# A change to a kernel

A Trainium2 kernel in raw Bass. Each change is traced through the code before it is run; then its result is given, and at the end why.

## The inputs

From the reference program:

~~~python
D_MODEL = 1024
BATCH = 1
SEQ = 512
DEPTH = 1
DEC_BATCH = 8
DEC_SEQ = 1
PAST_LEN = 4096
PAGE_SIZE = 128
HEAD_DIM = 64
W_MIX = D_MODEL
W_ATT = W_MIX // 2
W_MLSTM = W_MIX - W_ATT
H_ATT = W_ATT // HEAD_DIM
H_MLSTM = W_MLSTM // HEAD_DIM
DILATIONS = ((128, 1), (512, 4), (2048, 16))
MAX_WINDOW = 2048
ATT_BLOCK = 128
ROPE_THETA = 10000.0
CONV_W = 4
MLSTM_CHUNK = 64
PEER_HEADS = 8
PEER_NKEYS = 128
PEER_EXPERTS = PEER_NKEYS * PEER_NKEYS
PEER_DKEY = 256
PEER_TOPK = 16
PEER_BLOCK = 256
PROJ_SIZES = (W_ATT, W_ATT, W_ATT, 2 * W_MLSTM, W_MLSTM, 2 * H_MLSTM, W_MLSTM)
PROJ = sum(PROJ_SIZES)
EPS = 1e-6
NEG = -1e30
kernel_name = 'hymba_dilated_mlstm_peer_step'
_drawn_inputs = setup_inputs
def setup_inputs(seed: int = 0) -> dict:
    key = jax.random.key(seed)
    ks = jax.random.split(key, 24)
    f32 = jnp.float32
    def nrm(k, shape, scale):
        return scale * jax.random.normal(k, shape, f32)
    wb = min(MAX_WINDOW, PAST_LEN)
    forget_bias = jnp.linspace(3.0, 6.0, H_MLSTM, dtype=f32)
    b_gates = jnp.concatenate([nrm(ks[8], (DEPTH, H_MLSTM), 0.1),
                               forget_bias[None, :] + nrm(ks[9], (DEPTH, H_MLSTM), 0.1)], axis=-1)
    return {
        'x_prompt': nrm(ks[0], (BATCH, SEQ, D_MODEL), 1.0),
        'x_sample': nrm(ks[1], (DEC_BATCH, DEC_SEQ, D_MODEL), 1.0),
        'cache_attn_k': nrm(ks[2], (DEPTH, DEC_BATCH, wb, H_ATT, HEAD_DIM), 1.0),
        'cache_attn_v': nrm(ks[3], (DEPTH, DEC_BATCH, wb, H_ATT, HEAD_DIM), 1.0),
        'state_mlstm_C': nrm(ks[4], (DEPTH, DEC_BATCH, H_MLSTM, HEAD_DIM, HEAD_DIM), 0.1),
        'state_mlstm_n': nrm(ks[5], (DEPTH, DEC_BATCH, H_MLSTM, HEAD_DIM), 0.1),
        'state_mlstm_m': nrm(ks[6], (DEPTH, DEC_BATCH, H_MLSTM), 0.5),
        'state_mlstm_conv': nrm(ks[7], (DEPTH, DEC_BATCH, CONV_W - 1, 2 * W_MLSTM), 1.0),
        'norm1_g': 1.0 + nrm(ks[10], (DEPTH, D_MODEL), 0.02),
        'w_in': nrm(ks[11], (DEPTH, D_MODEL, PROJ), D_MODEL ** -0.5),
        'att_qnorm_g': 1.0 + nrm(ks[12], (DEPTH, HEAD_DIM), 0.02),
        'att_knorm_g': 1.0 + nrm(ks[13], (DEPTH, HEAD_DIM), 0.02),
        'b_gates': b_gates,
        'mlstm_conv_w': nrm(ks[14], (DEPTH, CONV_W, 2 * W_MLSTM), CONV_W ** -0.5),
        'mlstm_conv_b': nrm(ks[15], (DEPTH, 2 * W_MLSTM), 0.02),
        'mlstm_norm_g': 1.0 + nrm(ks[16], (DEPTH, W_MLSTM), 0.02),
        'w_out': nrm(ks[17], (DEPTH, W_MIX, D_MODEL), W_MIX ** -0.5),
        'norm2_g': 1.0 + nrm(ks[18], (DEPTH, D_MODEL), 0.02),
        'peer_w_query': nrm(ks[19], (DEPTH, D_MODEL, PEER_HEADS * PEER_DKEY), D_MODEL ** -0.5),
        'peer_qnorm_g': 1.0 + nrm(ks[20], (DEPTH, PEER_DKEY), 0.02),
        'peer_subkeys': nrm(ks[21], (DEPTH, PEER_HEADS, 2, PEER_NKEYS, PEER_DKEY // 2), (PEER_DKEY // 2) ** -0.5),
        'peer_u': nrm(ks[22], (DEPTH, PEER_EXPERTS, D_MODEL), D_MODEL ** -0.5),
        'peer_v': nrm(ks[23], (DEPTH, PEER_EXPERTS, D_MODEL), PEER_HEADS ** -0.5),
    }
def setup_inputs(seed=0):
    import zlib
    import numpy as np
    out = dict(_drawn_inputs(seed))
    spreads = {}
    factors = {'att_qnorm_g': 7.507,
     'att_knorm_g': 2.824,
     'mlstm_norm_g': 2.905,
     'norm2_g': 3.147,
     'peer_qnorm_g': 3.573}
    for name, (base, spread) in spreads.items():
        noise = np.random.default_rng([zlib.crc32(name.encode()), seed]).standard_normal(out[name].shape)
        drawn = base * np.exp(spread * noise) if base else spread * noise
        out[name] = jnp.asarray(drawn.astype(out[name].dtype))
    for name, factor in factors.items():
        out[name] = (out[name] * factor).astype(out[name].dtype)
    return out
~~~

## The kernel

This version passes the check below. Parts that the changes do not touch are left out, as marked.

~~~python
import math
import concourse.bass as bass
from concourse import mybir
F32 = mybir.dt.float32
BF16 = mybir.dt.bfloat16
U32 = mybir.dt.uint32
ALU = mybir.AluOpType
ACT = mybir.ActivationFunctionType
AX = mybir.AxisListType
P = 128
D = 1024
KT = D // P
SEQ = 512
DB = 8
NT = SEQ + DB
HALF = NT // 2
NPT = SEQ // P
NTT = NPT + 1
H = 8
DH = 64
WID = H * DH
CW = 4
TOPK = 16
NKEYS = 128
EPS = 1e-6
NEG = -1e30
LOWEST = -3.0e38
# ... lines 28 to 32 left out
GATED = SEQ - P
EXTRA = 8
DENSE = GATED - EXTRA
NBLK = GATED // TB
QUADS = TB // 4
# ... lines 38 to 41 left out
NSC = 16
TROWS = 10
# ... lines 44 to 49 left out
KEPT = EXTRA + P + DB
# ... lines 51 to 59 left out
COLT = 32
# ... lines 61 to 79 left out
    return P if i < NPT else DB
def queries_before(h):
# ... lines 82 to 96 stand in the diff
    u += [("mo", 0), ("sS",), ("mo", 1), ("sP",), ("mo", 2), ("mo", 3), ("S", *att[0]), ("S", *att[1])]
    for n in range(0, len(att), 2):
# ... lines 99 to 109 stand in the diff
        for g, a in queries_before(h):
            u += [("wq", 2 * g + a, f) for f in range(2)]
# ... lines 112 to 118 left out
def trunk_and_peer(nc, I, O):
# ... lines 120 to 129 left out
    def claim(eng, key):
        n = place[key]
        if n >= RING:
            eng.wait_ge(free[n % RING], n // RING)
        return bank[n % RING]
    def made(ins, key):
        ins.then_inc(full[place[key] % RING], 1)
    def arrived(eng, key):
        n = place[key]
        eng.wait_ge(full[n % RING], n // RING + 1)
        return bank[n % RING]
    def release(ins, key):
        ins.then_inc(free[place[key] % RING], 1)
    def emptied(eng, key):
        n = place[key]
        eng.wait_ge(free[n % RING], n // RING + 1)
    base = (nc.sbuf_base + 63) // 64 * 64
    def put(name, shape, dt, off):
        return nc.alloc_sbuf_tensor_at(name, shape, dt, offset=off)
    HT = KT * NT * 4
    a0 = base
    xT = put("xT", [P, KT, NT], F32, a0)
# ... lines 152 to 159 stand in the diff
    s_lists = put("s_lists", [DB * H, 3, TOPK], F32, c0 + 4352)
    s_vrow, s_arow, s_gate = s_lists[:, 0, :].bitcast(U32), s_lists[:, 1, :].bitcast(U32), s_lists[:, 2, :]
    s_tmp = put("s_tmp", [DB * H, 2, TOPK], F32, c0 + 4672)
# ... lines 163 to 166 left out
    t_dots, t_wts = [put(n, [P, TSLOTS], F32, c0 + 4928 + 4 * TSLOTS * (3 + k)) for k, n in enumerate(["t_dots", "t_wts"])]
    t_who = put("t_who", [P, 1], F32, c0 + 4928 + 20 * TSLOTS)
    xsel = put("xsel", [P, EXTRA], F32, c0 + 8064)
# ... lines 170 to 175 stand in the diff
    Pd = put("Pd", [DB, H], F32, c0 + 7712)
    k0 = c0 + 4 * NT * 4
    const = put("const", [P, C_END], F32, k0)
    par = put("par", [P, P_END], F32, k0 + C_END * 4)
    s_acc = put("s_acc", [P, D], F32, k0 + (C_END + P_END) * 4)
    ones = put("ones", [P, P], F32, k0 + (C_END + P_END + 1024) * 4)
# ... lines 182 to 187 stand in the diff
    column = const[:, C_COL:C_END].rearrange("p (b c) -> p b c", c=DB)
    maskt = const[:, C_MASK:C_MASK + SEQ]
# ... lines 190 to 199 left out
    nM = [put(f"nM{h}", [P, SEQ], F32, B0 + 8320 + 2048 * h if h < 4 else hs0 + 2048 * (h - 4)) for h in range(H)]
    C0 = B0 + HT
    sqT = put("sqT", [P, KT, NT], F32, C0)
    mqkT = put("mqkT", [P, KT, NT], F32, C0)
    hraw = put("hraw", [P, NTT, WID], F32, C0)
    ht = put("ht", [P, WID], F32, C0 + 12288)
# ... lines 206 to 211 left out
    qkT = put("qkT", [P, KT, NT], F32, D0)
    mixM = put("mixM", [P, 4, NT], F32, D0 + HT // 2)
    E0 = D0 + HT
# ... lines 215 to 219 left out
    ktok = put("ktok", [P, NPT, WID], F32, E0 + 10240)
    dm = [put(f"dm{b}", [P, NPT, P], F32, at) for b, at in enumerate((C0 + 10240, E0 + 18432))]
    F0 = E0 + 20480
    zv = put("zv", [P, NTT, WID], F32, F0)
    Cst = put("Cst", [DH + 1, H, DH], F32, F0 + 4096)
    sgo = put("sgo", [P, NTT, WID], F32, F0 + 10240)
    skT = put("skT", [P, 2 * H, P], F32, F0 + 10240)
    mv1 = put("mv1", [P, NTT, H, DH + 1], F32, F0 + 20480)
    G0 = F0 + 20480 + 10400
    Sb = [put(f"Sb{b}", [P, SEQ], F32, G0 + 2048 * b) for b in range(3)]
    Pb = [put(f"Pb{b}", [P, SEQ], F32, G0 + 6144 + 2048 * b) for b in range(3)]
    PTb = [put(f"PTb{b}", [P, NPT, P], F32, G0 + 12288 + 2048 * b) for b in range(3)]
    negmask = put("negmask", [P, SEQ], F32, G0 + 18432)
    rt = put("rt", [P, WID], F32, G0 + 12288)
# ... lines 234 to 243 stand in the diff
    sml = put("sml", [P, 512], F32, G0 + 16384)
    rstd2 = put("rstd2", [P, NT], F32, G0)
    W0 = G0 + 20480
# ... lines 247 to 250 left out
    X0 = W0 + 32768
    wg = put("wg", [P, KT, 16], F32, X0)
# ... lines 253 to 259 stand in the diff
    CI = [put(f"CI{b}", [P, TOPK], U32, E0 + 768 + 64 * b) for b in range(2)]
    abu = put("abu", [P, 2, TOPK], U32, E0 + 896)
# ... lines 262 to 317 left out
    ybank = [pa[:, m, :] for m in range(KT)]
    d_qk = nc.dram_tensor("d_qk", (2, DB, WID), F32).ap()
# ... lines 320 to 325 stand in the diff
    d_gate = nc.dram_tensor("d_gate", (NBLK, P, NKEYS, TB), F32).ap()
    d_act = nc.dram_tensor("d_act", (NG, P, GC, GATED), F32).ap()
    d_w = nc.dram_tensor("d_w", (NG, P, 2 * GC * GATED), BF16).ap()
    d_acts = nc.dram_tensor("d_acts", (NKEYS * P * KEPT, 1), F32).ap()
# ... lines 330 to 336 left out
    dve, act_o, pool_o = sems("dve_order act_order pool_order")
    ones_set, sq_done, h_done, head_squares, ax_done, ln_done, lf_done, m_done, enm_done = sems(
        "ones_set sq_done h_done head_squares ax_done ln_done lf_done m_done enm_done")
    conv_done, silu_done, kscaled, conv_out = sems("conv_done silu_done kscaled conv_out")
    rope_done, new_done, kp_out, vp_out, m_out = sems("rope_done new_done kp_out vp_out m_out")
    att_exp, att_inv, att_pv, att_out = sems(
        "att_exp att_inverse att_pv att_out")
    ml_diag, ml_exp, ml_wk, ml_norm = sems("ml_diag ml_exp ml_wk ml_norm")
    q_in = [sem(f"query_row_in{b}") for b in range(3)]
    n_in = [sem(f"row_maxima_in{half}") for half in range(2)]
    wa_made, wa_added = sems("attention_out_made attention_out_added")
    scr_g, scr_qk, scr_v = sems("scr_g scr_qk scr_v")
    sml_in, ss_in, h4_in, c_in = sems("sml_in ss_in h4_in c_in")
# ... lines 350 to 372 left out
    GAINS = NPT
# ... lines 374 to 379 left out
        def __call__(self, ins, signal=None):
# ... lines 381 to 384 left out
        def release(self, ins, key):
            release(ins, key)
            emptied(self.eng, key)
    ATT = [(i, h) for i in range(NPT) for h in range(H)]
    UNITS = [(h, i, P) for h in range(H) for i in range(NPT)] + [(H, NPT, DB * H)]
    TILE = [(P, H * TOPK)] * NPT + [(DB * H, TOPK)]
# ... lines 391 to 404 left out
    with nc.allow_non_contiguous_dma(reason="a few hundred small elements of the decode batch"), block as blk:
        @blk.sync
        def _(sp):
# ... lines 408 to 431 left out
            def load_query(b):
                sp.dma_start(qrow[b % 3][:, :], d_q[b].partition_broadcast(P)).then_inc(q_in[b % 3], 16)
# ... lines 434 to 437 left out
            sp.wait_ge(conv_done, 8)
            sp.wait_ge(conv_out, CONV_OUT)
# ... lines 440 to 446 stand in the diff
                load_cache(m)
                if m == 5:
                    load_weights(6)
            sp.wait_ge(ms_made, 1)
            sp.dma_start(d_h, sml[:, 170:202]).then_inc(par_in, 16)
# ... lines 452 to 458 left out
            sp.wait_ge(n_in[0], 64)
            for n in range(7, len(WGROUPS)):
                load_weights(n)
                if n == 9:
                    sp.dma_start(skT[:, :, :], I["sk"]).then_inc(const_in, 16)
# ... lines 464 to 467 left out
            def store_activations(g):
                sp.wait_ge(a_gelu, GC * (g + 1))
                if g < EARLY:
                    sp.dma_start(d_act[g], act_f[g % 2][:, :, 0:GATED]).then_inc(a_stored[g % 2], 16)
                kept = d_acts[GC * P * KEPT * g:GC * P * KEPT * (g + 1), :].rearrange("(c p b) o -> p c (b o)", p=P, b=KEPT)
                sp.dma_start(kept, act_f[g % 2][:, :, DENSE:NT]).then_inc(as_stored[g % 2], 16)
# ... lines 474 to 556 left out
        def _(pool):
# ... lines 558 to 563 left out
            pool.dma_start(O["convs"][:, :, 2, :], mqkT[:, :, SEQ:NT]).then_inc(conv_out, 16)
            pool.dma_start(O["convp"], mqkT[:, :, SEQ - 3:SEQ]).then_inc(conv_out, 16)
            pool.wait_ge(lf_done, 1)
            pool.dma_start(d_g[0].rearrange("b h -> h b"), ig[:, SEQ:NT]).then_inc(scr_g, 16)
            pool.dma_start(d_g[1].rearrange("b h -> h b"), lf[:, SEQ:NT]).then_inc(scr_g, 16)
            pool.wait_ge(m_done, 1)
            pool.dma_start(O["mp"], mrow[:, SEQ - 1:SEQ]).then_inc(m_out, 16)
            pool.wait_ge(h_done, KT)
            pool.dma_start(Cs[:, :, :], I["C0"]).then_inc(c_in, 16)
# ... lines 573 to 585 stand in the diff
            pool.dma_start(d_new, st[0:DB, 184:192]).then_inc(scr_v, 16)
            pool.wait_ge(scr_g, 32)
# ... lines 588 to 609 left out
            pool.dma_start(O["ks"], zk[0:DB, NPT, :]).then_inc(kp_out, 16)
# ... lines 611 to 617 left out
            for i in range(GAINS):
                emptied(pool, ("mo", i))
                pool.tensor_tensor(sgo[:, i, :], sgo[:, i, :], par[:, P_GM:P_GM + WID], ALU.mult).then_inc(pool_o, 1)
            def load_maxima(h):
                pool.dma_start(nM[h][:, :], d_n[h].partition_broadcast(P)).then_inc(n_in[h // 4], 16)
            def diagonal(h):
                pool.wait_ge(n_in[h // 4], 64)
                if h >= 2:
# ... lines 626 to 651 stand in the diff
                pool.wait_ge(sq2_done, m + 1)
                if m > 1:
                    pool.wait_ge(pool_o, GAINS + m - 1)
                pool.tensor_tensor(sq2sum[:, :], sq2sum[:, :] if m > 1 else sq2T[:, 0, :], sq2T[:, m, :], ALU.add
                                   ).then_inc(pool_o, 1)
# ... lines 657 to 662 left out
            for u, (h, i, r) in enumerate(UNITS):
                P4 = lambda x: x.then_inc(pool_o, 1)
                pool.wait_ge(one_hot, u + 1)
                P4(pool.tensor_copy(ixf[0:r, :, :], ixs[u % 4][0:r, :, :]))
                pool.wait_ge(pool_o, SQUARES + 5 * u + 1)
                P4(pool.tensor_tensor(picked[0:r], eq[u % 2][0:r], ixf[0:r, :, :].unsqueeze(3).to_broadcast(
                    [r, 2, TOPK, TOPK]), ALU.mult))
                for n, (src, dst) in enumerate(((picked, fold8), (fold8, fold4), (fold4, fold2))):
                    w = 8 >> n
                    pool.wait_ge(pool_o, SQUARES + 5 * u + 2 + n)
                    P4(pool.tensor_tensor(dst[0:r], src[0:r, :, 0:w, :], src[0:r, :, w:2 * w, :], ALU.add))
                pool.wait_ge(pool_o, SQUARES + 5 * u + 5)
# ... lines 675 to 680 left out
            for half in range(HALVES):
                for h in range(H):
                    at = EXTRA * (H * half + h)
# ... lines 684 to 712 left out
        def _(act):
            A = act.activation
            def copy(key, dst, src):
                release(A(dst, src, ACT.Copy), key)
            act.wait_ge(par_in, 16)
            for k in range(KT):
                act.wait_ge(x_in[k // 2], 16)
                A(hT[:, k, :], xT[:, k, :], ACT.Copy, scale=par[:, P_G1 + k:P_G1 + k + 1]).then_inc(h_done, 1)
            act.wait_ge(ax_done, 1)
            A(lfm[:, :], ax[:, :], ACT.Exp, scale=-1.0).then_inc(act_o, 1)
            act.wait_ge(act_o, 1)
            A(lfm[:, :], lfm[:, :], ACT.Ln, bias=1.0).then_inc(ln_done, 1)
# ... lines 725 to 733 left out
            for c in range(8):
                act.wait_ge(conv_done, c + 1)
# ... lines 736 to 741 stand in the diff
                release(A(zv[:, i, :], bk[:, :], ACT.Copy, scale=token_rms[:, i:i + 1]), ("v", i))
            def mlstm_v(i):
                bk = arrived(act, ("mv", i))
                release(A(mv1[:, i, :, 0:DH], bk[:, :].rearrange("p (h d) -> p h d", h=H), ACT.Copy,
                          scale=token_rms[:, i:i + 1]), ("mv", i))
# ... lines 747 to 752 left out
            release(A(mv1[0:DB, NPT, :, 0:DH], bk[COLT:COLT + DB, :].rearrange("p (h d) -> p h d", h=H), ACT.Copy,
                      scale=token_rms[0:DB, NPT:NTT]), ("vm8",))
            act.wait_ge(conv_out, CONV_OUT)
# ... lines 756 to 765 stand in the diff
                release(A(kT[:, :, i * P:(i + 1) * P], bk[:, :].rearrange("p (c t) -> p c t", c=4), ACT.Copy), ("kT", i))
            for i in range(NPT):
# ... lines 768 to 770 left out
            A(sml[:, 166:169], sml[:, 163:166], ACT.Exp).then_inc(ms_exp, 1)
            output_gate(0)
            act.wait_ge(s_neg, 1)
            A(SS[:, :], SS[:, :], ACT.Exp, bias=st[0:64, 141:142], accum_out=st[0:64, 142:143]).then_inc(s_exp, 1)
            for i in range(1, NPT):
                output_gate(i)
            def attended(i):
                act.wait_ge(att_pv, H // 2 * (i + 1))
                if i == 0:
# ... lines 780 to 805 stand in the diff
                A(Pb[n % 3][:, 0:(i + 1) * P], Sb[n % 3][:, 0:(i + 1) * P], ACT.Exp, scale=-1.0,
                  bias=st[:, 312 + n % 3:313 + n % 3],
                  accum_out=st[:, 20 + n % 16:21 + n % 16]).then_inc(att_exp, 1)
                if h == 3 and i >= 1:
                    attended(i - 1)
                if n - 2 in TURNED:
                    key = TURNED[n - 2]
                    bk = arrived(act, key)
                    if key[0] == "kt":
# ... lines 815 to 849 stand in the diff
                copy(("mM", i), mixM[:, :, i * P:i * P + r],
                     bk[:, 0:4 * r].rearrange("p (c t) -> p c t", c=4))
# ... lines 852 to 889 left out
            def evacuate(q):
# ... lines 891 to 894 left out
                at = 4 * (q % QUADS)
# ... lines 896 to 956 left out
        def _(v):
            do = Ordered(v, dve)
            tt, ts, stt = v.tensor_tensor, v.tensor_scalar, v.scalar_tensor_tensor
# ... lines 960 to 989 left out
            for n, dst in enumerate((ig, fx)):
                for f in range(2):
                    at = COLT * (2 * n + f)
                    t = slice(f * HALF, (f + 1) * HALF)
                    ins = tt(dst[:, t], bk[at:at + H, 0:HALF], rstd[at:at + H, t], ALU.mult)
# ... lines 995 to 1001 left out
            def decay_scans():
                v.wait_ge(ln_done, 1)
                do(tt(lf[:, :], fx[:, :], lfm[:, :], ALU.subtract), lf_done)
                do(v.tensor_tensor_scan(cumB[:, 0:SEQ], ones_row[:, :], lf[:, 0:SEQ], 0.0, ALU.mult, ALU.add))
                do(tt(arow[:, :], ig[:, 0:SEQ], cumB[:, 0:SEQ], ALU.subtract))
# ... lines 1007 to 1012 stand in the diff
                      par[:, P_CW:P_CW + 32].rearrange("p (c w) -> p c w", w=4)[:, :, j:j + 1].to_broadcast([P, KT, DB]),
# ... lines 1014 to 1138 left out
            def inverse_sum(n):
                v.wait_ge(att_exp, n + 1)
                v.reciprocal(st[:, 36 + n % 4:37 + n % 4], st[:, 20 + n % 16:21 + n % 16]).then_inc(att_inv, 1)
            def inverse_diagonal(n):
# ... lines 1143 to 1145 left out
                tt(inv_sum[n % 4][:, :], ident, st[:, 36 + n % 4:37 + n % 4].to_broadcast([P, P]), ALU.mult).then_inc(att_inv, 1)
# ... lines 1147 to 1150 left out
            for n, (i, h) in enumerate(ATT):
# ... lines 1152 to 1163 left out
                if n == 3 * DB + 1:
                    v.wait_ge(v_used, DB)
                    for g in range(3):
# ... lines 1167 to 1222 stand in the diff
            do(ts(nv, nv, 1.0 / DH, EPS, ALU.mult, ALU.add))
            add_attention_out(KT - 2, [1])
            inv_sqrt(ny, nv, na)
            for i in range(NTT):
                r = rows(i)
                h3 = hraw[0:r, i, :].rearrange("p (h d) -> p h d", h=H)
                ins = tt(h3, h3, ny[0:r, i * H:(i + 1) * H].unsqueeze(2).to_broadcast([r, H, DH]), ALU.mult)
                if i < NPT:
                    ins.then_inc(ml_norm, 1)
                else:
                    do(ins)
                    tt(hraw[0:r, i, :], hraw[0:r, i, :], sgo[0:r, i, :], ALU.mult).then_inc(ml_norm, 1)
# ... lines 1235 to 1265 left out
            at = {}
# ... lines 1267 to 1579 left out
        def _(pe):
            def product(dst, pairs, key=None, each=None):
                for n, (l, r) in enumerate(pairs):
                    if each:
                        pe.wait_ge(each, n + 1)
                    mm = pe.matmul(dst, l, r, start=(n == 0), stop=(n == len(pairs) - 1))
                if key:
                    made(mm, key)
                return mm
            def turn(dst, src, n):
                return pe.transpose(dst, src, ident[0:n, 0:n])
# ... lines 1591 to 1601 left out
            for k in range(KT):
                pe.wait_ge(h_done, k + 1)
                for n in range(2):
                    for f in range(2):
                        at = COLT * (2 * n + f)
# ... lines 1607 to 1641 left out
            pe.wait_ge(kscaled, 4)
            for n, key in enumerate((("sq",), ("sk",))):
                bk = claim(pe, key)
# ... lines 1645 to 1650 stand in the diff
                    pe.wait_ge(rope_done, 2 * NTT)
                for g, z in (("qT", zq), ("kT", zk)):
# ... lines 1653 to 1668 left out
            def decode_values(b):
                pe.wait_ge(v_weighted, b + 1)
                w = weights_arrived(pe, "mo")
                pe.matmul(dacc[3 * COLT:3 * COLT + DB, :], hT[:, b, SEQ:NT], w[:, b, :], start=(b == 0), stop=(b == DB - 1),
                          skip_group_check=True)
# ... lines 1674 to 1682 left out
            def scores(n):
                for i, h in ATT[n:n + 2]:
                    bk = claim(pe, ("S", i, h))
                    ps = slice(64 * (h % 2), 64 * (h % 2) + 64)
                    product(bk[:, 0:(i + 1) * P], [(qT[ps, i, h // 2, :], kT[ps, h // 2, 0:(i + 1) * P])],
                            ("S", i, h))
            def values(n):
# ... lines 1690 to 1692 left out
                if h == 0 and i >= 2:
                    pe.wait_ge(att_out, i - 1)
# ... lines 1695 to 1699 left out
            def turned(key):
                bk = claim(pe, key)
# ... lines 1702 to 1712 stand in the diff
                        mm = turn(bk[:, c * DB:(c + 1) * DB], dtok[:, c * P:(c + 1) * P], DB)
                made(mm, key)
# ... lines 1715 to 1723 left out
            for n, (i, h) in enumerate(ATT):
# ... lines 1725 to 1733 left out
                if n % 2 == 0 and n >= 2:
                    values(n - 2)
# ... lines 1736 to 1752 stand in the diff
                    if m >= 1:
# ... lines 1754 to 1792 stand in the diff
                pe.wait_ge(ml_norm, i + 1)
                for c in range(4):
# ... lines 1795 to 1931 left out
    for at, fn in ((C_COS, np.cos), (C_SIN, np.sin)):
# ... lines 1933 to 1941 left out
def kernel(x_prompt, x_sample, cache_attn_k, cache_attn_v, state_mlstm_C, state_mlstm_n, state_mlstm_m,
# ... lines 1943 to 1948 left out
    A = np.ascontiguousarray
# ... lines 1950 to 1954 left out
    at = dict(q=0, k=WID, v=2 * WID, mqk0=3 * WID, mqk1=4 * WID, mv=5 * WID, mo=6 * WID + 16)
# ... lines 1956 to 1977 left out
    ins = dict(
        const=const, par=par, sel=sel,
        xT=A(by_part(x_all.T)),
        wg=A(by_part(w[:, 6 * WID:6 * WID + 16])),
        w=A(np.stack([by_part(g) for g in groups])),
        cst=A(np.asarray(state_mlstm_conv)[0].reshape(DB, 3, KT, P).transpose(3, 2, 1, 0)),
        ck=A(np.asarray(cache_attn_k)[0].reshape(DB, NCACHE, WID)),
        cv=A(np.asarray(cache_attn_v)[0].reshape(DB, NCACHE, WID)),
        C0=A(np.asarray(state_mlstm_C)[0].reshape(P, 32, DH)),
        sk=A(np.asarray(peer_subkeys)[0].reshape(2 * H, NKEYS, P).transpose(2, 0, 1)),
# ... lines 1988 to 2012 left out
~~~

## The check

Each version is built for the chip and then run in the instruction-level simulator with its race detector on. The run must end, and the outputs must be finite and agree with the reference within bounds. A version can fail by a data race, a semaphore race, a deadlock, NaN or inf, wrong values, a read of memory that it has not written, or a refusal by the build. The simulator fills memory that was never written with NaN and refuses most reads of bytes that still belong to an earlier tile.

## Change 1, to the kernel above

~~~diff
--- before.py
+++ after.py
@@ -82,15 +82,15 @@
     if h == 0:
         return [(0, 0), (0, 1)]
     return ([(1, 0)] if h == 1 else []) + [(h, 1)] + ([(h + 1, 0)] if h + 1 < H else [])
-DECAYED = {28: (0, [0]), 29: (0, [1]), 30: (1, [0]), 31: (1, [1])}
+DECAYED = {28: 0, 30: 1}
 DECODED = {1: 2, 4: 3, 13: 4, 16: 5, 19: 6, 22: 7}
-TURNED = {8: ("kt", 0), 12: ("kt", 1), 16: ("kt", 2), 20: ("kt", 3), 24: ("aT",), 26: ("mA",)}
+TURNED = {8: ("kt", 0), 12: ("kt", 1), 16: ("kt", 2), 20: ("kt", 3), 26: ("mA",)}
 def psum_plan():
     u = [("n1", f) for f in range(2)]
     u += [("gg",)]
     u += [("mqk", c, f) for c in range(8) for f in range(2)] + [("rt",)]
     u += [("q", i) for i in range(NPT)] + [("qk8",)] + [(g, i) for g in ("k", "v") for i in range(NPT)]
-    u += [("vm8",), ("sq",), ("sk",)]
+    u += [("vm8",), ("sq",), ("sk",), ("aT",)]
     for i in range(NPT):
         u += [("mv", i), ("qT", i), ("kT", i)]
     att = [(i, h) for i in range(NPT) for h in range(H)]
@@ -99,11 +99,12 @@
         u += [("S", *at) for at in att[n + 2:n + 4]] + [("PT", *at) for at in att[n:n + 2]]
         if n in TURNED:
             u += [TURNED[n]]
-    pair = lambda h: [("ST", h + x, k) for k in range(3) for x in range(2)]
-    u += pair(0)
-    for h in range(0, H, 2):
-        u += [("NC", h), ("NC", h + 1)]
-        u += pair(h + 2) if h + 2 < H else []
+    diagonal = lambda pair: [("ST", 2 * pair + x) for x in range(2)]
+    u += [("CC", 0), ("CC", 1)] + diagonal(0) + [("CC", 2), ("CC", 3)]
+    for pair in range(H // 2):
+        u += diagonal(pair + 1) if pair + 1 < H // 2 else []
+        u += [("NC", 2 * pair + x) for x in range(2)]
+    u += [("CT",)]
     u += [("mM", i) for i in range(NTT)]
     u += [("wo", m, f) for m in range(8) for f in range(2)]
     for h in range(H):
@@ -152,8 +153,10 @@
     hs0 = a0 + HT
     h_hi = put("h_hi", [P, KT, NT], BF16, hs0)
     h_lo = put("h_lo", [P, KT, NT], BF16, hs0 + HT // 2)
-    ig, fx, lf, ax, lfm, cumB, nrow, mrow = [put(n, [H, NT], F32, hs0 + 2080 * k) for k, n in enumerate(
-        ["ig", "fx", "lf", "ax", "lfm", "cumB", "nrow", "mrow"])]
+    ig, lf, fx, ax, lfm, cumB, nrow, mrow = [put(n, [H, NT], F32, hs0 + 2080 * k) for k, n in enumerate(
+        ["ig", "lf", "fx", "ax", "lfm", "cumB", "nrow", "mrow"])]
+    rates = put("rates", [H, GATED + SEQ], F32, hs0 + 2080 * 2)
+    since, until = rates[:, 0:GATED], rates[:, GATED:GATED + SEQ]
     c0 = hs0 + HT
     tables = put("tables", [P, 4, GATED], BF16, c0)
     s_int = put("s_int", [DB * H, 3, TOPK], U32, c0 + 4160)
@@ -170,6 +173,7 @@
     ones_row = put("ones_row", [H, SEQ], F32, c0)
     arow = put("arow", [H, SEQ], F32, c0 + 2048)
     enm = put("enm", [H, SEQ], F32, c0 + 4096)
+    carried = put("carried", [P, H // 2, GATED], F32, c0)
     sSc = put("sSc", [P, 3, DB, H], F32, c0 + 6144)
     PTs = put("PTs", [P, 192], F32, c0 + 6912)
     dP = put("dP", [64, H], F32, c0 + 7680)
@@ -182,6 +186,7 @@
     st = put("stats", [P, 384], F32, k0 + (C_END + P_END + 1024 + 128) * 4)
     e0 = k0 + (C_END + P_END + 1024 + 128 + 384) * 4
     token_eps, token_rms, token_eps1 = st[:, 328:333], st[:, 333:338], st[:, 338:343]
+    final = st[:, 343:375]
     nv, na, ny = st[:, 192:232], st[:, 232:272], st[:, 272:312]
     ident = const[:, C_IDENT:C_IDENT + P]
     iota = const[:, C_IOTA:C_IOTA + P]
@@ -234,10 +239,10 @@
     rt2 = put("rt2", [P, WID], F32, G0 + 14336)
     rstd = put("rstd", [P, NT], F32, G0 + 16384)
     msq, mtmp = [put(n, [P, NT], F32, G0 + 8192 + 2080 * k) for k, n in enumerate(["msq", "mtmp"])]
-    OJ = [0, 512, 896, 1152]
-    Dm = [put(f"Dm{b}", [P, 1280], F32, (C0 if b < 2 else G0) + 5120 * (b % 2)) for b in range(4)]
-    decays = lambda h: Dm[h if h < 2 else 2 + h % 2]
-    sdm = [put(f"sdm{b}", [P, 1280], F32, G0 + 10240 + 5120 * b) for b in range(2)]
+    Dd = [put(f"Dd{h}", [P, NPT, P], F32, (C0 if h < 4 else G0) + 2048 * (h % 4)) for h in range(H)]
+    sdm = [put(f"sdm{b}", [P, NPT, P], F32, G0 + 8192 + 2048 * b) for b in range(4)]
+    qs = [put(f"qs{b}", [P, GATED], F32, G0 + 16384 + 1536 * b) for b in range(2)]
+    Cc = put("Cc", [P, NPT, H // 2, DH + 1], F32, E0)
     Cs = put("Cs", [P, 32, DH], F32, G0)
     Ct = put("Ct", [P, 32, DH], F32, G0 + 8192)
     kprod = put("kprod", [P, 3, WID], F32, G0 + 8192)
@@ -253,7 +258,6 @@
     cst = put("cst", [P, KT, 3, DB], F32, X0 + 512)
     convt = put("convt", [P, KT, 3, DB], F32, X0 + 1280)
     inv_sum = [put(f"inv_sum{b}", [P, P], F32, X0 + 512 * b) for b in range(4)]
-    wk = [put(f"wk{b}", [P, NPT, DH], F32, X0 + 1024 * b) for b in range(2)]
     assert X0 + 2048 <= nc.sbuf_usable_end, (X0 + 2048 - nc.sbuf_usable_end)
     vals = [put(f"vals{b}", [P, 2, TOPK], F32, E0 + 128 * b) for b in range(2)]
     ixs = [put(f"ixs{b}", [P, 2, TOPK], U32, E0 + 256 + 128 * b) for b in range(4)]
@@ -320,6 +324,7 @@
     d_v = nc.dram_tensor("d_v", (DB, WID), F32).ap()
     d_q = nc.dram_tensor("d_q", (DB, WID), F32).ap()
     d_n = nc.dram_tensor("d_n", (H, SEQ), F32).ap()
+    d_since = nc.dram_tensor("d_since", (H, GATED), F32).ap()
     d_g = nc.dram_tensor("d_g", (2, DB, H), F32).ap()
     d_new = nc.dram_tensor("d_new", (DB, H), F32).ap()
     d_h = nc.dram_tensor("d_h", (P, 32), F32).ap()
@@ -440,7 +445,7 @@
             for m in range(3):
                 load_cache(m)
             load_weights(5)
-            sp.wait_ge(scr_g, 64)
+            sp.wait_ge(scr_g, 80)
             for m in range(3):
                 load_query(m)
             for m in range(3, DB + 4):
@@ -573,13 +578,20 @@
             pool.wait_ge(m_done, 2)
             pool.wait_ge(scr_g, 32)
             pool.dma_start(d_n, nrow[:, 0:SEQ]).then_inc(scr_g, 16)
-            pool.wait_ge(scr_g, 48)
+            pool.wait_ge(enm_done, 2)
+            pool.dma_start(d_since, since).then_inc(scr_g, 16)
+            pool.wait_ge(scr_g, 64)
             pool.wait_ge(rope_done, NTT)
             pool.dma_start(d_q, zq[0:DB, NPT, :]).then_inc(scr_g, 16)
             emptied(pool, ("sq",))
             emptied(pool, ("sk",))
             for t in range(2):
                 pool.dma_start(d_qk[t], qks[t][:, :]).then_inc(scr_qk, 16)
+            pool.wait_ge(c_in, 16)
+            emptied(pool, ("aT",))
+            for x in range(2):
+                pool.dma_start(carried[DH * x:DH * (x + 1), :, :], d_since.rearrange("(p x) t -> x p t", x=2)[x]
+                               .partition_broadcast(DH)).then_inc(c_in, 16)
             emptied(pool, ("vm8",))
             pool.dma_start(d_v.rearrange("b (h d) -> b h d", h=H), mv1[0:DB, NPT, :, 0:DH]).then_inc(scr_v, 16)
             pool.wait_ge(new_done, 1)
@@ -626,26 +638,27 @@
                     pool.wait_ge(ml_exp, h - 1)
                 pool.tensor_tensor(dm[h % 2][:, :, :], nM[h][:, :].rearrange("p (j t) -> p j t", j=NPT),
                                    causal.unsqueeze(1).to_broadcast([P, NPT, P]), ALU.add).then_inc(ml_diag, 1)
+            def weigh_keys(j):
+                emptied(pool, ("kt", j))
+                keys = ktok[:, j, :].rearrange("p (h d) -> p h d", h=H)
+                pool.tensor_tensor(keys, keys, final[:, j * H:(j + 1) * H].unsqueeze(2).to_broadcast([P, H, DH]), ALU.mult
+                                   ).then_inc(ml_wk, 1)
             pool.wait_ge(par_in, 32)
             pool.wait_ge(v_used, DB)
             for h in range(4):
                 load_maxima(h)
+            pool.dma_start(hraw[0:DB, NPT, :], d_h.rearrange("(b x) v -> b x v", b=DB)).then_inc(h4_in, 16)
             pool.wait_ge(kp_out, KP_OUT)
             diagonal(0)
             diagonal(1)
+            for j in range(NPT):
+                weigh_keys(j)
             emptied(pool, ("S", *ATT[-1]))
             for h in range(4, H):
                 load_maxima(h)
-            diagonal(2)
-            diagonal(3)
-            pool.wait_ge(ml_wk, 2 * NPT)
-            for k in range(3):
-                emptied(pool, ("ST", 1, k))
-            pool.dma_start(hraw[0:DB, NPT, :], d_h.rearrange("(b x) v -> b x v", b=DB)).then_inc(h4_in, 16)
-            for h in range(4, H):
+            for h in range(2, H):
                 diagonal(h)
-            for h in range(H):
-                emptied(pool, ("NC", h))
+            emptied(pool, ("CT",))
             pool.dma_start(O["Cp"].rearrange("h v k -> v h k"), Cst[0:DH, :, :]).then_inc(Cp_out, 16)
             pool.dma_start(O["np"], Cst[DH:DH + 1, :, :]).then_inc(Cp_out, 16)
             for m in range(1, KT):
@@ -736,6 +749,8 @@
                 A(qkT[:, c, :], qkT[:, c, :], ACT.Silu).then_inc(silu_done, 1)
             act.wait_ge(m_done, 1)
             A(enm[:, :], mrow[:, 0:SEQ], ACT.Exp, scale=-1.0).then_inc(enm_done, 1)
+            act.wait_ge(m_done, 3)
+            A(rates[:, :], rates[:, :], ACT.Exp).then_inc(enm_done, 1)
             emptied(act, ("rt",))
             for i in range(NPT):
                 bk = arrived(act, ("v", i))
@@ -756,10 +771,13 @@
             for n, key in enumerate((("sq",), ("sk",))):
                 bk = arrived(act, key)
                 copy(key, qks[n][:, :], bk[0:DB, :])
+            bk = arrived(act, ("aT",))
+            A(st[:, 48:112], bk[:, 0:64], ACT.Copy)
+            copy(("aT",), final, bk[:, 64:96])
             def turned_tile(i):
                 if i == 0:
                     act.wait_ge(m_done, 1)
-                    act.wait_ge(scr_g, 32)
+                    act.wait_ge(scr_g, 64)
                 bk = arrived(act, ("qT", i))
                 release(A(qT[:, i, :, :], bk[:, :].rearrange("p (c t) -> p c t", c=4), ACT.Copy, scale=-1.0), ("qT", i))
                 bk = arrived(act, ("kT", i))
@@ -780,26 +798,15 @@
                     act.wait_ge(v_used, NPT)
                 A(mixA[:, :, i * P:(i + 1) * P], acc[i % 2][:, :].rearrange("p (c t) -> p c t", c=4), ACT.Copy
                   ).then_inc(att_out, 1)
-            def decay(h, parts=range(2)):
-                act.wait_ge(n_in[h // 4], 64)
+            def decay(h):
                 emptied(act, ("aT",))
-                if h >= 4:
-                    act.wait_ge(ml_wk, NPT * (h - 1))
-                    for k in range(3):
-                        emptied(act, ("ST", h - 2, k))
-                if 0 in parts:
-                    for j in range(NPT - 1):
-                        A(decays(h)[:, OJ[j] + P:OJ[j] + (NPT - j) * P], nM[h][:, (j + 1) * P:SEQ], ACT.Exp,
-                          bias=st[:, 48 + j * H + h:49 + j * H + h])
-                if 1 in parts:
-                    act.wait_ge(ml_diag, h + 1)
-                    for j in range(NPT):
-                        ins = A(decays(h)[:, OJ[j]:OJ[j] + P], dm[h % 2][:, j, :], ACT.Exp,
-                                bias=st[:, 48 + j * H + h:49 + j * H + h])
-                    ins.then_inc(ml_exp, 1)
+                act.wait_ge(ml_diag, h + 1)
+                for j in range(NPT):
+                    ins = A(Dd[h][:, j, :], dm[h % 2][:, j, :], ACT.Exp, bias=st[:, 48 + j * H + h:49 + j * H + h])
+                ins.then_inc(ml_exp, 1)
             for n, (i, h) in enumerate(ATT):
                 if n in DECAYED:
-                    decay(*DECAYED[n])
+                    decay(DECAYED[n])
                 emptied(act, ("S", i, h))
                 if n >= 3:
                     arrived(act, ("PT", *ATT[n - 3]))
@@ -815,35 +822,20 @@
                         if key[1] == 0:
                             act.wait_ge(kp_out, KP_OUT)
                         copy(key, ktok[:, key[1], :], bk[:, :])
-                    elif key[0] == "aT":
-                        copy(key, st[:, 48:112], bk[:, 0:64])
                     else:
                         copy(key, mixA[:, :, SEQ:NT], bk[:, 0:4 * DB].rearrange("p (c t) -> p c t", c=4))
+            decay(2)
             attended(NPT - 1)
             act.wait_ge(vp_out, VP_OUT)
-            emptied(act, ("aT",))
             act.wait_ge(att_out, NPT)
-            def keys_decayed(h):
-                b = h % 2
-                act.wait_ge(ml_exp, h + 1)
-                if h >= 2:
-                    arrived(act, ("NC", h - 2))
-                for j in range(NPT):
-                    last = OJ[j] + (NPT - j) * P - 1
-                    now = decays(h)[:, last:last + 1]
-                    if h == 0:
-                        emptied(act, ("kt", j))
-                    A(wk[b][:, j, :], ktok[:, j, h * DH:(h + 1) * DH], ACT.Copy, scale=now).then_inc(ml_wk, 1)
-            keys_decayed(0)
-            for h in range(H):
-                if h + 1 < H:
-                    keys_decayed(h + 1)
-                if h + 2 < H:
-                    decay(h + 2)
-                if h == 3:
+            for h in range(3, H):
+                decay(h)
+                if h == 4:
                     act.wait_ge(v_used, DB)
                     A(sgo[0:DB, NPT, :], dacc[3 * COLT:3 * COLT + DB, :], ACT.Sigmoid, scale=token_rms[0:DB, NPT:NTT]
                       ).then_inc(act_o, 1)
+            bk = arrived(act, ("CT",))
+            copy(("CT",), Cst[:, :, :].rearrange("p h k -> p (h k)"), bk[0:DH + 1, :])
             for i in range(NTT):
                 r = rows(i)
                 bk = arrived(act, ("mM", i))
@@ -1007,6 +999,12 @@
                 do(v.tensor_tensor_scan(nrow[:, 0:SEQ], ones_row[:, :], arow[:, :], 0.0, ALU.mult, ALU.max))
                 do(tt(mrow[:, 0:SEQ], cumB[:, 0:SEQ], nrow[:, 0:SEQ], ALU.add), m_done)
                 do(ts(nrow[:, 0:SEQ], nrow[:, 0:SEQ], -1.0, None, ALU.mult), m_done)
+                blocks = lambda x: x.rearrange("p (j t) -> p j t", t=P)
+                ends = nrow[:, P - 1:SEQ:P]
+                do(tt(blocks(since), blocks(nrow[:, P:SEQ]), ends[:, 0:NPT - 1].unsqueeze(2).to_broadcast(
+                    [H, NPT - 1, P]), ALU.subtract))
+                do(tt(blocks(until), blocks(arow[:, :]), ends.unsqueeze(2).to_broadcast([H, NPT, P]), ALU.add),
+                   m_done)
             v.wait_ge(cst_in, 16)
             for j in range(CW - 1):
                 do(tt(convt[:, :, j, :], cst[:, :, j, :],
@@ -1167,56 +1165,72 @@
                         do(tt(dtok[:, :], dtok[:, :], dacc[COLT * g:COLT * g + DB, :], ALU.add),
                            new_done if g == 2 else None)
             v.wait_ge(conv_out, CONV_OUT)
-            def scores_decayed(h):
-                for x in range(2):
-                    v.wait_ge(ml_exp, h + x + 1)
-                    if h >= 2:
-                        arrived(v, ("NC", h + x - 2))
-                for k, js in enumerate(((0,), (1, 3), (2,))):
-                    for x in range(2):
-                        bk = arrived(v, ("ST", h + x, k))
-                        for j in js:
-                            w, at = (NPT - j) * P, 3 * P if j == 3 else 0
-                            ins = tt(sdm[x][:, OJ[j]:OJ[j] + w], bk[:, at:at + w], decays(h + x)[:, OJ[j]:OJ[j] + w], ALU.mult)
-                            if j == js[-1]:
-                                release(ins, ("ST", h + x, k))
+            def states(j):
+                bk = arrived(v, ("CC", j))
+                new = bk[:, 0:(H // 2) * (DH + 1)].rearrange("p (c d) -> p c d", c=H // 2)
+                if j == 0:
+                    do.release(v.tensor_copy(Cc[:, 0, :, :], new), ("CC", 0))
+                else:
+                    kept = carried[:, :, j * P - 1:j * P].to_broadcast([P, H // 2, DH + 1])
+                    do(tt(Cc[:, j, :, :], Cc[:, j - 1, :, :], kept, ALU.mult))
+                    do.release(tt(Cc[:, j, :, :], Cc[:, j, :, :], new, ALU.add), ("CC", j))
+            def scores_decayed(pair):
+                for h in (2 * pair, 2 * pair + 1):
+                    v.wait_ge(ml_exp, h + 1)
+                    if h >= 4:
+                        arrived(v, ("NC", h - 4))
+                    bk = arrived(v, ("ST", h))
+                    release(tt(sdm[h % 4][:, :, :], bk.rearrange("p (j t) -> p j t", j=NPT), Dd[h][:, :, :], ALU.mult),
+                            ("ST", h))
+                do(tt(qs[pair % 2][:, :], qkT[:, pair, P:SEQ], carried[:, pair, :], ALU.mult), kscaled)
             def add_attention_out(m, fs=range(2)):
                 for f in fs:
                     t = slice(f * HALF, (f + 1) * HALF)
                     v.wait_ge(wa_made, 2 * m + f + 1)
                     do(tt(xT[:, m, t], xT[:, m, t], acc[f][:, 0:HALF], ALU.add), wa_added)
+            def heads_out(pair):
+                hs = range(2 * pair, 2 * pair + 2)
+                den = st[:, 112:120].rearrange("p (x i) -> p x i", x=2)
+                sums = [arrived(v, ("NC", h))[:, 0:NPT * (DH + 1)].rearrange("p (i d) -> p i d", i=NPT) for h in hs]
+                for x in range(2):
+                    do(v.tensor_copy(den[:, x, :], sums[x][:, :, DH]))
+                do(stt(den, den, -1.0, den, ALU.mult, ALU.max))
+                do(tt(den, den, st[:, 80:112].rearrange("p (i h) -> p h i", h=H)[:, 2 * pair:2 * pair + 2, :], ALU.max))
+                do(v.reciprocal(den, den))
+                for x, h in enumerate(hs):
+                    do.release(tt(hraw[:, 0:NPT, h * DH:(h + 1) * DH], sums[x][:, :, 0:DH],
+                                  den[:, x, :].unsqueeze(2).to_broadcast([P, NPT, DH]), ALU.mult), ("NC", h))
+            def heads_gated(pair):
+                cols = slice(2 * pair * DH, 2 * (pair + 1) * DH)
+                hh = hraw[:, 0:NPT, cols]
+                square = ht[:, :].rearrange("p (i d) -> p i d", i=NPT)
+                do(tt(square, hh, hh, ALU.mult))
+                do(v.tensor_reduce(nv[:, 0:NPT * H].rearrange("p (i h) -> p i h", h=H)[:, :, 2 * pair:2 * pair + 2],
+                                   square.rearrange("p i (x d) -> p i x d", x=2), AX.X, ALU.add))
+                if pair == 0:
+                    v.wait_ge(pool_o, GAINS)
+                do(tt(hh, hh, sgo[:, 0:NPT, cols], ALU.mult))
+            v.wait_ge(c_in, 48)
+            states(0)
+            states(1)
             scores_decayed(0)
-            def head_out(h):
-                bk = arrived(v, ("NC", h))
-                do(v.tensor_copy(Cst[:, h, :], bk[0:DH + 1, 4 * (DH + 1):4 * (DH + 1) + DH]))
-                num = bk[:, 0:4 * (DH + 1)].rearrange("p (i d) -> p i d", i=NPT)
-                den = st[:, 112:116]
-                do(v.tensor_copy(den, num[:, :, DH]))
-                do(stt(den, den, -1.0, den, ALU.mult, ALU.max))
-                do(tt(den, den, st[:, 80 + h:112:H], ALU.max))
-                do(v.reciprocal(den, den))
-                if h == 0:
-                    v.wait_ge(ml_wk, 2 * NPT)
-                hh = hraw[:, 0:NPT, h * DH:(h + 1) * DH]
-                do.release(tt(hh, num[:, :, 0:DH], den.unsqueeze(2).to_broadcast([P, NPT, DH]), ALU.mult), ("NC", h))
-                do(tt(ht[:, 0:NPT * DH].rearrange("p (i d) -> p i d", i=NPT), hh, hh, ALU.mult))
-                do(v.tensor_reduce(nv[:, h:NPT * H:H], ht[:, 0:NPT * DH].rearrange("p (i d) -> p i d", i=NPT),
-                                   AX.X, ALU.add))
-                if h == 0:
-                    v.wait_ge(pool_o, GAINS)
-                do(tt(hh, hh, sgo[:, 0:NPT, h * DH:(h + 1) * DH], ALU.mult))
-            for h in range(0, H, 2):
-                if h >= 2:
-                    scores_decayed(h)
-                    add_attention_out(h - 1)
-                if h + 2 < H:
-                    add_attention_out(h)
-                head_out(h)
-                head_out(h + 1)
-                if h == 2:
+            states(2)
+            states(3)
+            PAIRS = H // 2
+            for pair in range(PAIRS):
+                if pair + 1 < PAIRS:
+                    scores_decayed(pair + 1)
+                    add_attention_out(2 * pair)
+                else:
+                    add_attention_out(2 * pair - 1)
+                heads_out(pair)
+                if pair + 2 < PAIRS:
+                    add_attention_out(2 * pair + 1)
+                heads_gated(pair)
+                if pair == 0:
                     v.wait_ge(h4_in, 16)
                     head_stat(hraw[0:DB, NPT, :], ht, NPT)
-                if h == 4:
+                if pair == 2:
                     v.wait_ge(act_o, 2)
                     do(tt(sgo[0:DB, NPT, :], sgo[0:DB, NPT, :], par[0:DB, P_GM:P_GM + WID], ALU.mult))
             add_attention_out(KT - 2, [0])
@@ -1645,6 +1659,12 @@
                 for c in range(4):
                     mm = turn(bk[0:DB, c * P:(c + 1) * P], qkT[:, 4 * n + c, SEQ:NT], P)
                 made(mm, key)
+            bk = claim(pe, ("aT",))
+            pe.wait_ge(enm_done, 2)
+            for x, src in enumerate((arow, enm, until)):
+                for i in range(NPT):
+                    mm = turn(bk[:, x * 32 + i * H:x * 32 + (i + 1) * H], src[:, i * P:(i + 1) * P], H)
+            made(mm, ("aT",))
             for i in range(NPT):
                 token_tile("mv", i)
                 if i == 0:
@@ -1702,11 +1722,6 @@
                 if key[0] == "kt":
                     for c in range(4):
                         mm = turn(bk[:, c * P:(c + 1) * P], qkT[:, 4 + c, key[1] * P:(key[1] + 1) * P], P)
-                elif key[0] == "aT":
-                    pe.wait_ge(enm_done, 1)
-                    for x, src in enumerate((arow, enm)):
-                        for i in range(NPT):
-                            mm = turn(bk[:, x * 32 + i * H:x * 32 + (i + 1) * H], src[:, i * P:(i + 1) * P], H)
                 else:
                     pe.wait_ge(new_done, 2)
                     for c in range(4):
@@ -1736,17 +1751,24 @@
                 if n - 1 in TURNED:
                     turned(TURNED[n - 1])
             values(len(ATT) - 2)
-            def decay_scores(h, ks):
-                for k, js in ((k, js) for k, js in enumerate(((0,), (1, 3), (2,))) if k in ks):
-                    bks = [claim(pe, ("ST", h + x, k)) for x in range(2)]
-                    for j in js:
-                        w, at = (NPT - j) * P, 3 * P if j == 3 else 0
-                        for x in range(2):
-                            ps = slice(64 * x, 64 * x + 64)
-                            mm = product(bks[x][:, at:at + w],
-                                         [(qkT[ps, 4 + h // 2, j * P:(j + 1) * P], qkT[ps, h // 2, j * P:SEQ])])
-                            if j == js[-1]:
-                                made(mm, ("ST", h + x, k))
+            def chunk_states(j):
+                bk = claim(pe, ("CC", j))
+                emptied(pe, ("mv", j))
+                pe.wait_ge(ml_wk, j + 1)
+                for h in range(H):
+                    mm = pe.matmul(bk[DH * (h % 2):DH * (h % 2 + 1), h // 2 * (DH + 1):(h // 2 + 1) * (DH + 1)],
+                                   ktok[:, j, h * DH:(h + 1) * DH], mv1[:, j, h, :], start=True, stop=True,
+                                   skip_group_check=True)
+                made(mm, ("CC", j))
+            def diagonal_scores(pair):
+                bks = [claim(pe, ("ST", 2 * pair + x)) for x in range(2)]
+                for j in range(NPT):
+                    t = slice(j * P, (j + 1) * P)
+                    for x in range(2):
+                        ps = slice(DH * x, DH * (x + 1))
+                        mm = product(bks[x][:, t], [(qkT[ps, 4 + pair, t], qkT[ps, pair, t])])
+                        if j == NPT - 1:
+                            made(mm, ("ST", 2 * pair + x))
             def attention_out(m, fs=range(2)):
                 w = weights_arrived(pe, f"wo{m // 4}")
                 for f in fs:
@@ -1754,39 +1776,49 @@
                         pe.wait_ge(wa_added, 2 * (m - 1) + f + 1)
                     product(acc[f][:, 0:HALF], [(w[:, k, (m % 4) * P:(m % 4 + 1) * P], mixA[:, k, halves[f]])
                                                 for k in range(4)]).then_inc(wa_made, 1)
-            decay_scores(0, [0, 1])
-            def numerators(h):
-                b = h % 2
-                bk = claim(pe, ("NC", h))
-                for k in range(3):
-                    emptied(pe, ("ST", h, k))
-                if h == 0:
-                    for i in range(NPT):
-                        emptied(pe, ("mv", i))
+            def numerators(pair):
+                hs = range(2 * pair, 2 * pair + 2)
+                bks = [claim(pe, ("NC", h)) for h in hs]
+                for h in hs:
+                    emptied(pe, ("ST", h))
+                pe.wait_ge(kscaled, 4 + pair + 1)
+                for j in range(NPT - 1):
+                    emptied(pe, ("CC", j))
                 for i in range(NPT):
-                    product(bk[:, i * (DH + 1):(i + 1) * (DH + 1)],
-                            [(sdm[b][:, OJ[j] + (i - j) * P:OJ[j] + (i - j + 1) * P], mv1[:, j, h, :])
-                             for j in range(i + 1)])
-                pe.wait_ge(ml_wk, NPT * (h + 1))
-                product(bk[0:DH + 1, 4 * (DH + 1):4 * (DH + 1) + DH], [(mv1[:, j, h, :], wk[b][:, j, :]) for j in range(NPT)],
-                        ("NC", h))
+                    out = slice(i * (DH + 1), (i + 1) * (DH + 1))
+                    for x, h in enumerate(hs):
+                        mm = pe.matmul(bks[x][:, out], sdm[h % 4][:, i, :], mv1[:, i, h, :], start=True, stop=(i == 0))
+                    for x, h in enumerate(hs):
+                        ps = slice(DH * x, DH * (x + 1))
+                        if i > 0:
+                            mm = pe.matmul(bks[x][:, out], qs[pair % 2][ps, (i - 1) * P:i * P], Cc[ps, i - 1, pair, :],
+                                           start=False, stop=True)
+                        if i == NPT - 1:
+                            made(mm, ("NC", h))
+            chunk_states(0)
+            chunk_states(1)
+            diagonal_scores(0)
+            chunk_states(2)
+            chunk_states(3)
             emptied(pe, ("mA",))
-            pe.wait_ge(att_out, NPT)
-            attention_out(0, [0])
-            decay_scores(0, [2])
-            attention_out(0, [1])
-            for h in range(0, H, 2):
-                if 2 <= h < H - 2:
-                    attention_out(h)
-                numerators(h)
-                numerators(h + 1)
-                if h + 2 < H:
-                    decay_scores(h + 2, [0, 1])
-                    attention_out(h + 1, [0])
-                    decay_scores(h + 2, [2])
-                    attention_out(h + 1, [1])
+            for pair in range(H // 2):
+                if pair + 1 < H // 2:
+                    diagonal_scores(pair + 1)
+                    if pair == 0:
+                        pe.wait_ge(att_out, NPT)
+                    attention_out(2 * pair)
+                else:
+                    attention_out(2 * pair - 1)
+                numerators(pair)
+                if pair + 2 < H // 2:
+                    attention_out(2 * pair + 1)
             attention_out(KT - 2)
             attention_out(KT - 1)
+            emptied(pe, ("CC", NPT - 1))
+            bk = claim(pe, ("CT",))
+            for c in range(H // 2):
+                mm = turn(bk[0:DH + 1, c * P:(c + 1) * P], Cc[:, NPT - 1, c, :], P)
+            made(mm, ("CT",))
             for i in range(NTT):
                 r = rows(i)
                 bk = claim(pe, ("mM", i))
~~~

### Trace

1. Hunks in order.
   - Plan: `DECAYED` now maps to one head, `aT` moves to after `sk`, the `ST`/`NC` layout is rebuilt, and `CC` and `CT` are added.
   - Buffers: `lf` and `fx` swap slots. New are `rates` (hs0+4160), `carried` (c0), `final` (st 343:375), `Dd`, `sdm` ×4, `qs` and `Cc` (E0). `wk` goes.
   - DRAM: `d_since`. The `scr_g` total becomes 80.
   - Pool: the `d_since` store, the `carried` loads, `weigh_keys`, and an earlier `d_h` load.
   - ACT: the `rates` exp, early `aT` copies, shorter `decay`, and the `CT` copy.
   - DVE: `since`/`until`, `states`, `scores_decayed`, `heads_out`, `heads_gated`.
   - PE: early `aT`, `chunk_states`, `diagonal_scores`, `numerators`, `CT`.

2. `rates` is [8, 384+512] fp32, 3584 bytes, from hs0+4160 to hs0+7744. That is over `fx` (4160..6240) and `ax` (6240..8320). Could it hit live data? `fx` is last read by `do(tt(lf, fx, lfm))`, earlier on DVE and ordered by `do`. `ax` is read by ACT's Exp before `ln_done`, which DVE waits on. `lf`, still read by the `d_g` DMA, has moved to slot 1. This explains the swap.

3. Values. `nrow` is negated first, so `since` = M_end(j) − M_t for t in block j+1, three blocks of 128. `until` = a_s − M_end(j), four blocks. All 896 columns are written before `A(rates, Exp)` under `m_done` 3. Both exponents are at most 0 because M is a running maximum that includes a_s, so there is no overflow.

4. `scr_g`: two `d_g` DMAs bring it to 32. The pool waits for 32, issues `d_n` (48) and, after `enm_done` 2, `d_since` (64). It then waits for 64 before issuing `d_q` (80). ACT waits for 64 before writing `qT`, and SP waits for 80. Can `d_q` supply part of the 64? No: it is issued only behind the pool's own wait. The DRAM read-back of `d_since` also lies behind that wait.

5. `turned_tile(0)` moves its wait from 32 to 64, which suggests that `kT` lies over this area. The other reader is PE's transpose of `until`. ACT runs `arrived(act, ("aT",))` before any turned tile, so that read is complete too. `aT` uses 12 transposes of 8 columns, 96 in all, and `final` takes 64:96.

6. `carried` occupies c0..c0+6144, over `ones_row`, `arow` and `enm`. The pool waits `emptied(pool, ("aT",))`, so PE's reads of `arow` and `enm` are complete. The scans that read `ones_row` precede `m_done` 3. `c_in`: the pool waits for 16 before adding 32, and DVE waits for 48, so no partial count is met. Layout: partition 64x+d, pair p holds head 2p+x.

7. `weigh_keys(j)` waits for `kt` j to be emptied. `final` was written before `aT` was released, and both operands are in SBUF. `ml_wk` reaches 1..4 and PE waits for j+1. Could the pool block ACT here? ACT's `decay(0)` and `decay(1)` at n=28 and n=30 need `ml_diag` 1 and 2, which are issued before `weigh_keys`. `decay(2)` needs `diagonal(2)`, which follows `emptied S` for the last unit and `ml_exp` 1. No cycle.

8. Ring order. The plan gives CC0 CC1 ST0 ST1 CC2 CC3, then ST2 ST3 NC0 NC1, ST4 ST5 NC2 NC3, ST6 ST7 NC4 NC5, NC6 NC7, CT. PE claims the same sequence. DVE consumes states 0,1, scores 0, states 2,3, then scores(pair+1) and heads_out(pair). Before ST4 is claimed, ST2 and ST3 have consumers that precede it. `attention_out` on PE runs 0,1,2,3,4,5 then 6,7. DVE adds 0, 1 (after heads_out 0), 2, 3, 4, 5, then 6 and 7. These agree, so the wa counts do not cross.

9. `chunk_states`: `ktok[:, j, head]` is [128,64] and `mv1` is [128,65]. The output is 64 partitions by 65 columns at 65·(h//2), ending at 260 in one bank. Each product has `start=True` and nothing accumulates, so clearing the bank's bits costs nothing. `states(j)` multiplies by `carried[..., j*P-1]`, which is M_end(j−1) − M_end(j): index 127 for j=1 and 383 for j=3. Correct.

10. `numerators`: for i=0 only the diagonal product. For i=2, `start=True` on `sdm`, then `start=False` with `qs[(1)*128:256]` and `Cc[:, 1]`. The bank's start clears only finished groups, and the two heads use two banks. Row tiles of 64 partitions: bank x only ever takes rows 64x, so two row tiles do not meet in one bank. That is the danger in the Trainium skill's PSUM page.

11. Reuse. `sdm[h%4]` for h=4 waits `arrived NC 0`. `qs[0]` for pair 2 follows `NC 1`. `kscaled` rises above 4 by one per pair and PE waits 5..8. `sdm` and `qs` lie over `Pb`, `PTb`, `sml` and `negmask`. DVE waits for ST0 before writing, and per the skill's TensorE page matmuls complete in program order, so PE's attention reads are past. `Dd[4..7]` over `Sb`/`Pb0` follow `att_out` NPT.

12. `hraw` rows 0..3 cover exactly `Dd[0..3]` (C0..C0+8192). Does `heads_out(0)` destroy a decay still needed? It runs after `scores_decayed(1)`, which reads `Dd[2]` and `Dd[3]` under `ml_exp` 3 and 4 and ends in a `do` that waits for its own, later instruction. Closed.

13. The `d_h` load into `hraw[0:DB, NPT]` (C0+8192..10240) is now issued straight after `v_used`. `Dd` no longer reaches there and `dm0` starts at C0+10240. Whether a decode buffer such as `dtok` lies there is in lines left out. The same goes for which names lie at E0 under `Cc`. PE's attention reads and the pool's `kp_out` wait both precede CC0, so the plausible occupants are finished.

14. `heads_out`: `den` is [128,2,4] in st 112:120. The `enm` view `p h i` gives [128,2,4]. Each op has one PSUM input. `heads_gated` squares 512 columns into `ht` and reduces [128,4,2,64] to [128,4,2]. Shapes agree. Who else uses st 116:120 or 343:375 is not printed.

15. `CT`: the transpose of [128,65] gives [65,128] at 128c, so column 64h+k, which is `Cst[v, h, k]`. ACT writes `Cst` after `vp_out` and `att_out`. The pool's output waits `emptied CT`.

16. Nothing printed fails. The riskiest new access is `kT` written over `rates`, closed by `act.wait_ge(scr_g, 64)` together with `arrived(act, ("aT",))`. What remains open is unseen placement, chiefly the early `d_h` load and the added `st` columns, where a data race would be the likely form. The forecast is a pass.

Verdict before the run: it passes the check (chance of passing: 77 in 100).

### Result

The version passed the check.

## Why change 1 passed

A near version read memory that it had not written, or went out of bounds:

~~~text
RuntimeError: Attempt to read data for sbuf tensor rates_62 (id: 19) accessed memory that's potentially conflicting with
  - since_60 (line 149, 
~~~

From that version to this one:

~~~diff
--- before.py
+++ after.py
@@ -154,8 +154,8 @@
     h_hi = put("h_hi", [P, KT, NT], BF16, hs0)
     h_lo = put("h_lo", [P, KT, NT], BF16, hs0 + HT // 2)
-    ig, fx, lf, ax, lfm, cumB, nrow, mrow = [put(n, [H, NT], F32, hs0 + 2080 * k) for k, n in enumerate(
-        ["ig", "fx", "lf", "ax", "lfm", "cumB", "nrow", "mrow"])]
-    since, until = [put(n, [H, w], F32, hs0 + 2080 * 3 + at) for n, w, at in (("since", GATED, 0), ("until", SEQ, 4 * GATED))]
-    rates = put("rates", [H, GATED + SEQ], F32, hs0 + 2080 * 3)
+    ig, lf, fx, ax, lfm, cumB, nrow, mrow = [put(n, [H, NT], F32, hs0 + 2080 * k) for k, n in enumerate(
+        ["ig", "lf", "fx", "ax", "lfm", "cumB", "nrow", "mrow"])]
+    rates = put("rates", [H, GATED + SEQ], F32, hs0 + 2080 * 2)
+    since, until = rates[:, 0:GATED], rates[:, GATED:GATED + SEQ]
     c0 = hs0 + HT
     tables = put("tables", [P, 4, GATED], BF16, c0)
@@ -580,5 +580,5 @@
             pool.dma_start(d_n, nrow[:, 0:SEQ]).then_inc(scr_g, 16)
             pool.wait_ge(enm_done, 2)
-            pool.dma_start(d_since, since[:, :]).then_inc(scr_g, 16)
+            pool.dma_start(d_since, since).then_inc(scr_g, 16)
             pool.wait_ge(scr_g, 64)
             pool.wait_ge(rope_done, NTT)
@@ -1002,7 +1002,7 @@
                 blocks = lambda x: x.rearrange("p (j t) -> p j t", t=P)
                 ends = nrow[:, P - 1:SEQ:P]
-                do(tt(blocks(since[:, :]), blocks(nrow[:, P:SEQ]), ends[:, 0:NPT - 1].unsqueeze(2).to_broadcast(
+                do(tt(blocks(since), blocks(nrow[:, P:SEQ]), ends[:, 0:NPT - 1].unsqueeze(2).to_broadcast(
                     [H, NPT - 1, P]), ALU.subtract))
-                do(tt(blocks(until[:, :]), blocks(arow[:, :]), ends.unsqueeze(2).to_broadcast([H, NPT, P]), ALU.add),
+                do(tt(blocks(until), blocks(arow[:, :]), ends.unsqueeze(2).to_broadcast([H, NPT, P]), ALU.add),
                    m_done)
             v.wait_ge(cst_in, 16)
~~~

The easiest place to break is ACT's `A(rates[:, :], rates[:, :], ACT.Exp)`, which reads 896 columns, 3584 bytes, that DVE wrote through `since` and `until`. The line that keeps it right is `since, until = rates[:, 0:GATED], rates[:, GATED:GATED + SEQ]`: the subtract into `since` and the add into `until` are writes to the tensor `rates` itself, and `m_done` 3 puts them before the Exp.

The near version placed `since`, `until` and `rates` with three separate `put` calls over the same bytes (hs0+6240 to hs0+9824). DVE wrote under the first two names and a read came under the third. Its message says that reading `rates_62` met memory potentially conflicting with `since_60`. The printed part names only the tensors; the reader is likely ACT's Exp. The deciding rule comes from the message and the stated check: the simulator refuses most reads, under a new name, of bytes that still belong to another tensor, even where address and order are right.

The same step moved `rates` to hs0+4160 and swapped `lf` with `fx`, so that it covers `fx` and `ax`, both already read, while `lf` stays outside for its `d_g` store. Whether the old placement would pass with slices was not run. The refusal concerns ownership by name, and no printed page gives the chip such a rule.

The trace in hindsight. The forecast was right. Steps 2 and 3 carry most of it: `rates` covers only spent `fx` and `ax`, and all 384 + 512 = 896 columns are written before the Exp. No step asked under which name they were written, so the line defining the slices was never used.

Step 9 is false where it says `carried[..., j*P-1]` is M_end(j−1) − M_end(j): `d_since` is stored after `enm_done` 2, so `carried` holds the exponential of that difference.

Step 10 is false: "bank x only ever takes rows 64x". Each `NC` bank takes four products over all 128 rows (`sdm[h % 4][:, i, :]`) and three over 64.

Step 14 is false: "Each op has one PSUM input". The `stt`, the max and the reciprocal on `den` have none.

Steps 5 and 16 guessed `kT`'s place from a moved wait; its allocation is left out. Step 13 said the names at E0 under `Cc` are in lines left out, but printed lines place `vals`, `ixs`, `CI` and `abu` there; it guessed any others. The pass settles its doubts about the early `d_h` load and step 14's about the `st` columns, in the simulator only.

To carry over. When a change writes a buffer in parts and reads it whole, check that the parts are slices of the one allocated tensor: this simulator refused a read through a second allocation over the same bytes, whatever the semaphores order.
